# A change to a kernel

A Trainium2 kernel in raw Bass. Each change is traced through the code before it is run; then its result is given, and at the end why.

## The inputs

From the reference program:

~~~python
D_MODEL = 1024
BATCH = 1
SEQ = 256
DEPTH = 2
CHUNK = 64
D_MIX = D_MODEL
D_LRU = D_MIX // 2
LRU_BLOCKS = 8
LRU_BLOCK = D_LRU // LRU_BLOCKS
CONV_WIDTH = 4
LRU_C = 8.0
D_ATTN = D_MIX - D_LRU
HEAD_DIM = 64
N_Q_HEADS = D_ATTN // HEAD_DIM
N_KV_HEADS = 2
Q_PER_KV = N_Q_HEADS // N_KV_HEADS
D_KV = N_KV_HEADS * HEAD_DIM
WINDOW = 128
WINDOW_CHUNKS = WINDOW // CHUNK
BAND = WINDOW_CHUNKS * CHUNK
ROT_DIM = HEAD_DIM // 4
ROPE_THETA = 500000.0
MASK_VALUE = -1e30
OFF_GATE = D_LRU
OFF_Q = 2 * D_LRU
OFF_K = OFF_Q + D_ATTN
OFF_V = OFF_K + D_KV
D_IN = OFF_V + D_KV
D_FF = 2816
N_EXPERTS = 8
TOP_K = 2
D_FF_EXPERT = 2816
MOE_BLOCK = 256
N_DENSE = (DEPTH + 1) // 2
N_MOE = DEPTH // 2
DEEPNORM_ALPHA = (2 * DEPTH) ** 0.25
DEEPNORM_BETA = (8 * DEPTH) ** -0.25
LN_EPS = 1e-5
kernel_name = 'hybrid_rglru_swa_moe_deepnorm'
F32 = jnp.float32
~~~

The reference program's inputs, by name, type and shape:

~~~text
x: float32 [1, 256, 1024]
ln1_g: float32 [2, 1024]
ln1_b: float32 [2, 1024]
w_in: float32 [2, 1024, 1792]
conv_w: float32 [2, 4, 512]
conv_b: float32 [2, 512]
lru_wa: float32 [2, 8, 64, 64]
lru_ba: float32 [2, 512]
lru_wx: float32 [2, 8, 64, 64]
lru_bx: float32 [2, 512]
lru_lambda: float32 [2, 512]
attn_sink: float32 [2, 8]
w_out: float32 [2, 1024, 1024]
ln2_g: float32 [2, 1024]
ln2_b: float32 [2, 1024]
ffn_w_gate: float32 [1, 1024, 2816]
ffn_w_up: float32 [1, 1024, 2816]
ffn_w_down: float32 [1, 2816, 1024]
router_w: float32 [1, 1024, 8]
router_b: float32 [1, 8]
exp_w_gate: float32 [1, 8, 1024, 2816]
exp_w_up: float32 [1, 8, 1024, 2816]
exp_w_down: float32 [1, 8, 2816, 1024]
~~~

## The kernel

This version passes the check below. Parts that the changes do not touch are left out, as marked.

~~~python
from contextlib import ExitStack
import numpy as np
import concourse.bass as bass
from concourse import mybir
F32 = mybir.dt.float32
F32R = mybir.dt.float32r
I32 = mybir.dt.int32
U32 = mybir.dt.uint32
ALU = mybir.AluOpType
ACT = mybir.ActivationFunctionType
AX = mybir.AxisListType.X
P = 128
T = 256
NT = T // P
D = 1024
# ... lines 16 to 27 left out
NCH = F // FC
NE = 8
ALPHA = float((2 * DEPTH) ** 0.25)
# ... lines 31 to 33 left out
RING = 11
# ... lines 35 to 41 left out
FFP = 3 * NCH
# ... lines 43 to 63 left out
NARROW = 64
CLASSES = "WNWNWNWN"
NJ = len(CLASSES)
EXTRA = 8
# ... lines 68 to 73 left out
NTAB = NJ + EXTRA + 1
def piece_of(m):
    J, i = divmod(m, FFP)
# ... lines 77 to 94 left out
class Steps:
    def __init__(self, eng, sem):
        self.eng, self.sem, self.base, self.k = eng, sem, 0, 0
# ... lines 98 to 100 left out
    def mark(self, ins):
        self.k += 1
        ins.then_inc(self.sem, 1)
    def settle(self):
        self.eng.wait_ge(self.sem, self.base + self.k)
def build(nc, W, x_d, par_d, wbd_d, gb_d, cst_d, rt_d, out_d):
    with ExitStack() as ctx:
        def sb(name, shape, dt=F32):
            return ctx.enter_context(nc.sbuf_tensor(name, shape, dt))
        def sem(name):
            return ctx.enter_context(nc.semaphore(name))
# ... lines 112 to 131 left out
        bnst = sb("bnst", [P, NT, 2, 6])
        mv = sb("mv", [P, NT, 2])
        rstd = sb("rstd", [P, NT])
        eps = sb("eps", [P, 1])
# ... lines 136 to 142 left out
        S = sb("S", [P, NT, P])
        ST = sb("ST", [P, NT, P], F32R)
        he = sb("he", [P, FC])
        yh = sb("yh", [P, D], F32R)
        yl = sb("yl", [P, D], F32R)
# ... lines 148 to 151 left out
        acc = sb("acc", [P, NT, D])
# ... lines 153 to 160 left out
        def region(first, n, pat=None, **kw):
            r = scr[:, first:first + n]
# ... lines 163 to 187 left out
        def small(first, n, pat=None, **kw):
            r = msc[:, first:first + n]
            return r.rearrange(pat, **kw) if pat else r
        lg = small(0, 16, "p (t e) -> p t e", t=NT)
        mx8 = small(16, 16, "p (t e) -> p t e", t=NT)
        ix8 = small(32, 16, "p (t e) -> p t e", t=NT)
        ixf = small(48, 16, "p (t e) -> p t e", t=NT)
        oh = small(64, 32, "p (a t e) -> p a t e", a=2, t=NT)
        mk = small(96, 16, "p (t e) -> p t e", t=NT)
        tw = small(112, 8, "p (a t) -> p a t", a=4)
        wt_e = small(120, 16, "p (t e) -> p t e", t=NT)
        ps_e = small(136, 16, "p (t e) -> p t e", t=NT)
        wt = small(152, 2 * (NTAB + 1), "p (t e) -> p t e", t=NT)
        ps_ = small(188, 2 * NTAB, "p (t e) -> p t e", t=NT)
# ... lines 202 to 207 stand in the diff
        def grid(first):
            return tabs[:, first:first + NTAB * NE].rearrange("p (j e) -> p j e", j=NTAB)
        key, rank, small_e, job, cap = (tab(NE * i) for i in range(5))
        more1, more2, more, at1, at2 = (tab(NE * i) for i in range(5, 10))
        off, part, ej = (tab(80 + 20 * i, NTAB) for i in range(3))
# ... lines 213 to 217 left out
        dump = raw[RING - 1][:, D:2 * D]
        y32 = raw[RING - 1][:, 0:512]
        bank = ctx.enter_context(nc.psum_tensor("bank", [P, 8, 512], F32))
# ... lines 221 to 277 left out
        xTb_rdy = sem("xTb_rdy")
        yh_sb = sem("yh_sb")
        acc0_rdy = sem("acc0_rdy")
        p_rdy = sem("p_rdy")
        pt_ps = sem("pt_ps")
# ... lines 283 to 289 stand in the diff
        xb_rdy = sem("xb_rdy")
        var_rdy = sem("var_rdy")
        std_rdy = sem("std_rdy")
        gu0_ps = sem("gu0_ps")
        silu_rdy = sem("silu_rdy")
        h_rdy = sem("h_rdy")
# ... lines 296 to 305 left out
        cnt_rdy = sem("cnt_rdy")
        cnt_ps = sem("cnt_ps")
        pool_step = sem("pool_step")
        freed = sem("narrow_piece_freed")
        xr_sb = sem("xr_sb")
# ... lines 311 to 318 stand in the diff
        xgl_rdy = sem("xgl_rdy")
        st_ps = sem("st_ps")
        st_sb = sem("st_sb")
        yl_sb = sem("yl_sb")
        sc_ps = sem("sc_ps")
        acc_rdy = sem("acc_rdy")
        dve_step = sem("dve_step")
        dve_tail = sem("dve_tail")
        out_done = sem("out_done")
        block = ctx.enter_context(nc.Block())
        SB = (0, 1, 7, 6)
        LB = (6, 7, 0, 1)
        def xbank(t, g):
            return 6 * t + g
        @block.sync
        def _(sp):
            sp.dma_start(x[:, 0, :], x_d[0]).then_inc(x_in[0], 16)
            sp.dma_start(raw[0][:, 0:HW], W[0][:, 0:HW]).then_inc(first_half, 16)
            sp.dma_start(raw[0][:, HW:PW], W[0][:, HW:PW]).then_inc(raw_in[0], 16)
            sp.dma_start(x[:, 1, :], x_d[1]).then_inc(x_in[1], 16)
# ... lines 339 to 341 left out
            with sp.Fori(1, rounds) as r:
                for s in range(RING):
                    sp.wait_ge(used, r * (2 * RING) + 2 * (s + 1 - RING))
                    sp.dma_start(raw[s][:, :], W[bass.ds(r * RING + s, 1)].rearrange("a p n -> (a p) n")
                                 ).then_inc(raw_in[s], 16)
            for m in range(NJ * FFP):
# ... lines 348 to 354 left out
                elif m >= SLOTS:
# ... lines 356 to 358 left out
                    else:
                        sp.wait_ge(freed, n * FFP + i + 1)
# ... lines 361 to 368 left out
                sp.dma_start(piece_slot(s), W[bass.ds(base + (STREAM + i), 1)].rearrange("a p n -> (a p) n")
                             ).then_inc(raw_in[s], 16)
            sp.wait_ge(tab_rdy, 2)
            extra = sp.value_load(extra_i[0:1, 0:1], min_val=0, max_val=EXTRA)
            with sp.If(extra > 0):
                with sp.Fori(0, extra) as x_:
                    base = sp.value_load(jobs_i[0:1, bass.ds(x_ + NJ, 1)], min_val=0, max_val=(NE - 1) * FFP)
                    for i in range(FFP):
                        s = i % RING
                        held = i - RING + FFP
                        if i < RING:
                            held = max(held, max(range(SEQ.index(s), NJ * FFP, SLOTS)) - (NJ - 1) * FFP)
                        sp.wait_ge(freed, x_ * FFP + (held + 1 + FFP * (NJ // 2 - 1)))
                        sp.dma_start(raw[s][:, :], W[bass.ds(base + (STREAM + i), 1)].rearrange("a p n -> (a p) n")
                                     ).then_inc(raw_in[s], 16)
            for n in range(2):
                sp.wait_ge(x_rdy, 2 * (2 * DEPTH - 1) * NT + n + 1)
                sp.dma_start(out_d[1][:, n * 512:(n + 1) * 512],
                             acc[:, 1, n * 512:(n + 1) * 512]).then_inc(out_done, 16)
            sp.wait_ge(out_done, 16 * 2 * NT)
        @block.gpsimd
        def _(pool):
# ... lines 391 to 393 left out
            def low(p):
                for h in range(2):
                    pool.wait_ge(hi_rdy, 2 * p + h + 1)
                    nc.gpsimd.tensor_tensor(low_of(p)[:, h * HW:(h + 1) * HW], piece_slot(place(p)[0])[:, h * HW:(h + 1) * HW],
                                            whi[:, p % SPLIT, h * HW:(h + 1) * HW].bitcast(F32),
                                            ALU.subtract).then_inc(pool_lo, 1)
            def job_tables():
# ... lines 401 to 405 left out
                def by_e(a):
                    return a.unsqueeze(2).broadcast_to([P, NE, NE])
# ... lines 408 to 432 left out
                G.tensor_copy(jobs_i[:, 0:NJ], ej[:, 0:NJ]).then_inc(order_rdy, 1)
# ... lines 434 to 470 left out
                G.tensor_tensor(ps_, ps_, off.unsqueeze(1).broadcast_to([P, NT, NTAB]), ALU.add).then_inc(tab_rdy, 1)
                link(G.tensor_tensor(prod, in0, rows(key), ALU.mult))
                total(ej, prod, prod)
                G.tensor_copy(jobs_i[:, NJ:], ej[:, NJ:]).then_inc(tab_rdy, 1)
                by_token(wt[:, :, 1:NTAB + 1], wt_e).then_inc(tab_rdy, 1)
            for l in range(DEPTH):
# ... lines 477 to 490 left out
                else:
                    job_tables()
                    pool.wait_ge(freed, LAST_SPARE + (NJ // 2 - 1) * FFP + 1)
# ... lines 494 to 500 left out
        def _(pe):
# ... lines 502 to 675 left out
            def downmm(slot, wlow, k, parts, st, en, t):
# ... lines 677 to 679 left out
                for n in range(2):
                    nc.tensor.matmul(bank[:, 2 + 2 * t + n, :], sh, wh[:, n * 512:(n + 1) * 512], start=st, stop=False,
                                     skip_group_check=True)
# ... lines 683 to 700 left out
            def dense():
# ... lines 702 to 715 left out
                def turn_h(c):
                    pe.wait_ge(h_rdy, NT * (c + 1))
# ... lines 718 to 727 left out
                for i, (kind, c) in enumerate(FFORDER[:T_MID]):
                    if i < 2:
                        continue
                    for t in range(NT):
# ... lines 732 to 739 left out
                        else:
                            if kind == "A":
                                pe.wait_ge(h_rdy, NT * (c - 1) + t + 1)
# ... lines 743 to 753 left out
                def turn_last(t):
                    pe.wait_ge(h_rdy, NT * (NCH - 1) + t + 1)
# ... lines 756 to 771 left out
            def gather(b, m):
                for k in range(4):
                    kk = 4 * b + k
                    for t in range(NT):
                        last = nc.tensor.matmul(bank[:, 4 + b, k * P:k * P + m], x[:, t, kk * P:(kk + 1) * P],
                                                S[:, t, 0:m], start=(t == 0), stop=(t == NT - 1))
                last.then_inc(xg_ps, 1)
            def gather_rows():
                for t in range(NT):
                    for n in range(2):
                        last = nc.tensor.matmul(bank[n * NARROW:(n + 1) * NARROW, 4, :], S[:, t, 0:NARROW],
                                                x[:, t, n * 512:(n + 1) * 512], start=t == 0, stop=t == NT - 1,
                                                skip_group_check=True)
# ... lines 785 to 790 left out
            def scatter_wide(t, n, b):
                nc.tensor.matmul(bank[:, b, :], ST[:, t, :], yh[:, n * 512:(n + 1) * 512], start=True, stop=False)
                nc.tensor.matmul(bank[:, b, :], ST[:, t, :], yl[:, n * 512:(n + 1) * 512], start=False,
                                 stop=True).then_inc(sc_ps, 1)
            def scatter_narrow(t):
                for n in range(2):
                    r = slice(n * NARROW, (n + 1) * NARROW)
                    nc.tensor.matmul(bank[:, 4 + n, :], ST[r, t, :], yh[r, 0:512], start=True, stop=False,
                                     skip_group_check=True)
                for n in range(2):
                    r = slice(n * NARROW, (n + 1) * NARROW)
                    nc.tensor.matmul(bank[:, 4 + n, :], ST[r, t, :], yl[r, 0:512], start=False, stop=True,
                                     skip_group_check=True).then_inc(sc_ps, 1)
            def narrow_piece(kind, c, slot, h):
                w = piece_slot(slot)
                for k in (2 * h, 2 * h + 1):
                    if kind == "D":
                        n = k % 2
                        last = nc.tensor.matmul(bank[n * NARROW:(n + 1) * NARROW, 2, :],
                                                hT[:, c % 2, h * NARROW:(h + 1) * NARROW],
                                                w[:, h * D + n * 512:h * D + (n + 1) * 512],
                                                start=c == 0 and h == 0, stop=c == NCH - 1 and h == 1,
                                                skip_group_check=True)
                        continue
                    kk = 4 * "AB".index(kind) + k
                    gu = w[:, k * 512:(k + 1) * 512].rearrange("p (a n) -> p a n", a=2)
                    for n in range(2):
                        last = nc.tensor.matmul(
                            bank[n * NARROW:(n + 1) * NARROW, c % 2, 0:FC].rearrange("p (a n) -> p a n", a=2),
# ... lines 820 to 826 stand in the diff
                        pe.wait_ge(yl_sb, J)
                        pe.wait_ge(st_sb, J)
                    else:
                        pe.wait_ge(acc_rdy, J * 4 - 2)
                    if wide_before:
                        scatter_wide(t, 0, 4)
                        scatter_wide(t, 1, 5)
# ... lines 834 to 839 stand in the diff
                        else:
                            for n in range(2):
                                last = nc.tensor.matmul(bank[n * NARROW:(n + 1) * NARROW, 7, t * P:(t + 1) * P],
# ... lines 843 to 849 stand in the diff
                    if wide_after:
                        gather(halves[i], WIDE)
                    elif halves[i] == 0:
                        gather_rows()
                    else:
                        turn_rows(J // 2 + 1)
            def wide_job(J, n, first):
                def turn_h(c):
                    pe.wait_ge(h_rdy, NT * NCH + J * NCH + c + 1)
                    transpose_h(lambda t, k: he[:, k * P:(k + 1) * P], 1)
                for i, (kind, c) in enumerate(FFORDER):
                    slot = (STREAM + n * FFP + i) % SPLIT
                    wl = low_slot(home(J, i)[0])
                    for h in range(2):
                        pe.wait_ge(lo_rdy, 2 * (STREAM + n * FFP + i) + h + 1)
                        if kind == "D":
                            if h == 0:
                                if c == 0:
                                    if first:
                                        pe.wait_ge(cnt_rdy, 1)
                                    else:
                                        pe.wait_ge(yl_sb, J)
# ... lines 872 to 876 left out
                                pe.wait_ge(xgl_rdy, 2 * n + "AB".index(kind) + 1)
                            for k in (2 * h, 2 * h + 1):
                                last = gate_up(slot, wl, "AB".index(kind), k, xgh, xgl, 0, c % 2)
                        last.then_inc(used, 1)
                        if i == T_MID and h == 0:
# ... lines 882 to 889 stand in the diff
                    gather_rows()
                    turn_rows(n + 1)
                def turn_h(c):
                    pe.wait_ge(h_rdy, J * NCH + (NT * NCH + c + 1))
                    for n in range(2):
                        last = nc.tensor.matmul(bank[n * NARROW:(n + 1) * NARROW, 6, 0:P],
                                                he[:, n * NARROW:(n + 1) * NARROW], ident[:], start=True, stop=True)
                    last.then_inc(hT_ps, 1)
                for i, (kind, c) in enumerate(FFORDER):
                    slot, there = home(J, i)
                    pe.wait_ge(raw_in[slot], there)
                    for h in range(2):
                        if kind == "D" and h == 0:
                            if c == 0:
                                pe.wait_ge(yl_sb, J)
                            pe.wait_ge(hT_sb, n * NCH + (c + 1))
                        if kind != "D" and c == 0 and h == 0:
                            pe.wait_ge(xg_sb, n + 1)
                        last = narrow_piece(kind, c, slot, h)
                        if h:
                            last.then_inc(freed, 1)
                        if i == T_MID and h == 0:
# ... lines 912 to 918 stand in the diff
                        if t == 1 and g == 1:
                            pe.wait_ge(xTb_rdy, 1)
                        else:
                            pe.wait_ge(xTa_rdy, 2 * t + g + 1)
# ... lines 923 to 949 left out
            gather(1, WIDE)
            for J in range(NJ):
                if J == NJ - 2:
                    extra = pe.value_load(extra_i[0:1, 0:1], min_val=0, max_val=EXTRA)
# ... lines 954 to 973 stand in the diff
            act.dma_start(ident[:], cst_d[:, 0:P]).then_inc(ident_in, 16)
            def hi_half(p, h):
                if p == 0 and h == 0:
                    act.wait_ge(first_half, 16)
# ... lines 978 to 981 left out
                nc.scalar.activation(whi[:, p % SPLIT, h * HW:(h + 1) * HW], piece_slot(place(p)[0])[:, h * HW:(h + 1) * HW],
                                     ACT.Copy).then_inc(hi_rdy, 1)
# ... lines 984 to 986 left out
            def split_x(ph, t):
                for g in range(2):
                    act.wait_ge(xT_ps, 4 * ph + 2 * t + g + 1)
                    nc.scalar.activation(xTh[:, 4 * g:4 * g + 4, t * P:(t + 1) * P],
                                         bank[:, xbank(t, g), :].rearrange("p (k t) -> p k t", k=4),
                                         ACT.Copy).then_inc(xTh_rdy, 1)
            def std(ph, then_hi):
                for t in range(NT):
# ... lines 995 to 997 left out
                    nc.scalar.activation(rstd[:, t:t + 1], mv[:, t, 1:2], ACT.Sqrt, bias=eps[:, 0:1]).then_inc(std_rdy, 1)
# ... lines 999 to 1002 left out
                    if ph == 2:
                        for g in range(2 - t):
                            act.wait_ge(xT_ps, 12 + 2 * t + g + 1)
                            nc.scalar.activation(xT[:, 4 * g:4 * g + 4, t * P:(t + 1) * P],
                                                 bank[:, xbank(t, g), :].rearrange("p (k t) -> p k t", k=4),
                                                 ACT.Copy).then_inc(xTa_rdy, 1)
            def mixer(l):
                p0 = l * (MIXP + FFP)
                if l == 0:
# ... lines 1012 to 1017 left out
                    nc.scalar.activation(nsp[:, 2], nsp[:, 1], ACT.Exp, scale=-1.0).then_inc(nsp_e, 1)
                hi(p0 + 2)
                def rows_out(j, b, o):
                    act.wait_ge(used, 2 * (p0 + j + 1))
                    nc.scalar.activation(qkv[:, :, o * 256:(o + 1) * 256],
                                         bank[:, b, :].rearrange("p (t n) -> p t n", t=NT),
                                         ACT.Copy).then_inc(qkv_sb, 1)
                    hi(p0 + j + 3)
                def sigmoids(cp):
                    for g in range(2):
                        b = cp if g == 0 else 7 - cp
                        act.wait_ge(gate_ps, 4 * l + 2 * cp + g + 1)
                        for c in range(2):
                            o = TAPS * CT + (1 + g) * CT + 2 * cp + c
                            last = nc.scalar.activation(ri[:, g, 2 * cp + c, :], bank[:, b, c * T:(c + 1) * T],
                                                        ACT.Sigmoid, bias=par[:, l, o:o + 1])
# ... lines 1034 to 1036 left out
                for j in range(2):
                    act.wait_ge(used, 2 * (p0 + j + 3))
                    nc.scalar.activation(up[:, 2 * j:2 * j + 2, TAPS:TAPS + T],
                                         bank[:, j, :].rearrange("p (c t) -> p c t", c=2), ACT.Copy).then_inc(u_sb, 1)
# ... lines 1041 to 1057 left out
                for b in range(2):
                    act.wait_ge(qT_ps, 3 * l + b + 1)
                    nc.scalar.activation(qT[:, 2 * b:2 * b + 2, :], bank[:, 3 + b, :].rearrange("p (r t) -> p r t", r=2),
                                         ACT.Copy).then_inc(qT_sb, 1)
                act.wait_ge(qT_ps, 3 * l + 3)
                nc.scalar.activation(kT[:, :, CH:CH + T], bank[:, 2, :].rearrange("p (g t) -> p g t", g=NKV),
                                     ACT.Copy).then_inc(qT_sb, 1)
                act.wait_ge(v_rdy, l + 1)
                nc.scalar.activation(ri[:, 0], tmp[:], ACT.Sqrt).then_inc(sq_rdy, 1)
                gelu(0)
                gelu(1)
                for g in range(2):
                    act.wait_ge(ylru_rdy, 2 * l + g + 1)
                    nc.scalar.activation(xTh[:, 2 * g:2 * g + 2, :], tmp[:, 2 * g:2 * g + 2, :],
                                         ACT.Copy).then_inc(yh_rdy, 1)
# ... lines 1073 to 1075 left out
                for b in range(4):
                    act.wait_ge(s_max, 5 * l + b + 1)
                    for r in range(4):
                        n = 4 * b + r
                        last = nc.scalar.activation(pr[:, b, r, :], bank[:, SB[b], r * P:(r + 1) * P], ACT.Exp,
                                                    bias=sm[:, 1, n:n + 1], scale=0.125, accum_out=sm[:, 2, n:n + 1])
# ... lines 1082 to 1086 left out
                for b in range(2):
                    act.wait_ge(pt_ps, 4 * l + b + 1)
                    nc.scalar.activation(pt[:, b], bank[:, SB[b], :].rearrange("p (r q) -> p r q", r=4),
                                         ACT.Copy).then_inc(pt_sb, 1)
                for g in range(2):
                    act.wait_ge(o_ps, 2 * l + g + 1)
                    nc.scalar.activation(xTh[:, 4 + 2 * g:6 + 2 * g, :],
                                         bank[:, g, :].rearrange("p (r t) -> p r t", r=2), ACT.Copy).then_inc(yh_rdy, 1)
                    hi_half(p0 + 10, g)
                hi(p0 + 11)
                nc.scalar.activation(junk[:, 2 * l:2 * l + 1], ident[:, 0:1], ACT.Sqrt)
                hi_half(p0 + 12, 0)
                std(2 * l, p0 + 12)
            def dense():
                def high_h(c):
                    act.wait_ge(hT_ps, c + 1)
                    nc.scalar.activation(hbuf[c % 2][0], bank[:, 6:8, 0:FC], ACT.Copy).then_inc(hTh_rdy, 1)
                def high_last(t):
# ... lines 1105 to 1108 left out
                    nc.scalar.activation(hbuf[(NCH - 1) % 2][0][:, t, :], bank[:, 6 + t, 0:FC],
                                         ACT.Copy).then_inc(hTh_rdy if t else hTh0_rdy, 1)
                nc.scalar.activation(junk[:, 4:5], ident[:, 0:1], ACT.Silu)
                for i in range(FFP):
# ... lines 1113 to 1127 left out
                    if i < NT:
                        act.wait_ge(x_rdy, 2 * (i + 1))
                        for n in range(2):
                            nc.scalar.activation(bank[:, 2 + 2 * i + n, :], x[:, i, n * 512:(n + 1) * 512], ACT.Copy,
                                                 scale=ALPHA).then_inc(seed_rdy, 1)
# ... lines 1133 to 1137 left out
                    if i == FFP - 1:
                        nc.scalar.activation(junk[:, 1:2], ident[:, 0:1], ACT.Sqrt)
# ... lines 1140 to 1147 left out
            for t in range(NT):
                nc.scalar.activation(acc[:, t, :], x[:, t, :], ACT.Copy, scale=ALPHA).then_inc(acc0_rdy, 1)
            def rows_wide(J, n):
                for b in range(2):
                    act.wait_ge(xg_ps, 2 * J + b + 1)
                    nc.scalar.activation(xgh[:, 4 * b:4 * b + 4], bank[:, 4 + b, :].rearrange("p (k s) -> p k s", k=4),
                                         ACT.Copy).then_inc(xgh_rdy, 1)
            def rows_out(J):
                act.wait_ge(tab_rdy, 3)
                act.wait_ge(xg_ps, 2 * J + 1)
                nc.scalar.activation(xr, bank[:, 4, :], ACT.Copy).then_inc(xr_sb, 1)
            def rows_narrow(J):
                act.wait_ge(xg_ps, 2 * J + 2)
                nc.scalar.activation(xg[:].rearrange("p (n j) s -> p n j s", n=2),
                                     bank[:, 5, :].rearrange("p (j n s) -> p n j s", j=4, n=2),
                                     ACT.Copy).then_inc(xg_sb, 1)
            def expert_split(J, n, i, h):
                q = STREAM + n * FFP + i
                if h == 0:
                    act.wait_ge(raw_in[home(J, i)[0]], home(J, i)[1])
# ... lines 1168 to 1175 stand in the diff
                if wide_before:
                    nc.scalar.activation(yh[:], bank[:, 2:4, :].rearrange("p b n -> p (b n)"), ACT.Copy).then_inc(yh_sb, 1)
                else:
                    nc.scalar.activation(yh[:, 0:512], bank[:, 2, :], ACT.Copy).then_inc(yh_sb, 1)
            def wide_job(J, n, first):
                def high_h(c):
                    act.wait_ge(hT_ps, NCH + J * NCH + c + 1)
                    nc.scalar.activation(hth[:, c % 2, :], bank[:, 6, 0:FC], ACT.Copy).then_inc(hTh_rdy, 1)
# ... lines 1184 to 1187 left out
                for i in range(FFP):
                    if i == 0 and not first:
                        act.wait_ge(freed, n * FFP)
# ... lines 1191 to 1195 left out
                    if i == ST_AT:
                        copy_ST(J)
                    if i == (FIRST_XR_AT if first else XR_AT):
# ... lines 1199 to 1208 left out
            def narrow_job(J, n, wide_before, next_wide):
                if not wide_before:
                    rows_out(J)
                    rows_narrow(J)
                def turned(c):
                    act.wait_ge(hT_ps, J * NCH + (NCH + c + 1))
                    nc.scalar.activation(hT[:, c % 2, 0:P], bank[:, 6, 0:P], ACT.Copy).then_inc(hT_sb, 1)
                def silu(c):
                    act.wait_ge(freed, n * FFP + (STEP[("B", c)] + 1))
                    nc.scalar.activation(he[:, 0:P], bank[:, c % 2, 0:P], ACT.Silu).then_inc(silu_rdy, 1)
                for i in range(FFP):
                    if i == 0:
                        if wide_before:
                            act.wait_ge(used, 2 * (STREAM + (n + 1) * FFP))
                        else:
                            act.wait_ge(freed, n * FFP)
                        y_high(J, wide_before)
                    if i in H_AT:
                        silu(H_AT[i])
# ... lines 1228 to 1234 stand in the diff
                        rows_wide(J + 1, n + 1)
                if next_wide:
                    for i in range(2):
                        for h in range(2):
                            expert_split(J + 1, n + 1, i, h)
            rows_wide(0, 0)
            nc.scalar.activation(junk[:, 5:6], ident[:, 0:1], ACT.Silu)
            for J in range(NJ):
                if CLASSES[J] == "W":
                    wide_job(J, J // 2, J == 0)
                else:
                    narrow_job(J, J // 2, True, J < NJ - 1)
            extra = act.value_load(extra_i[0:1, 0:1], min_val=0, max_val=EXTRA)
# ... lines 1248 to 1263 stand in the diff
                nc.scalar.activation(acc[:, 0, n * 512:(n + 1) * 512], bank[:, LB[n], :], ACT.Copy,
                                     scale=rstd[:, 0:1]).then_inc(xs_rdy, 1)
            for n in range(2):
                act.wait_ge(xb_rdy, n + 1)
                act.dma_start(out_d[0][:, n * 512:(n + 1) * 512], acc[:, 0, n * 512:(n + 1) * 512]).then_inc(out_done, 16)
        @block.vector
        def _(dve):
            chain = Steps(dve, dve_step)
            link = chain.link
            V = nc.vector
            def lo_half(p, h):
# ... lines 1275 to 1278 left out
                V.tensor_tensor(low_of(p)[:, h * HW:(h + 1) * HW], piece_slot(place(p)[0])[:, h * HW:(h + 1) * HW],
                                whi[:, p % SPLIT, h * HW:(h + 1) * HW].bitcast(F32),
                                ALU.subtract).then_inc(lo_rdy, 3 if after_pool else 1)
# ... lines 1282 to 1284 left out
            def split_x(ph, t):
                for g in range(2):
                    dve.wait_ge(xTh_rdy, 4 * ph + 2 * t + g + 1)
                    V.tensor_tensor(xTl[:, 4 * g:4 * g + 4, t * P:(t + 1) * P],
                                    bank[:, xbank(t, g), :].rearrange("p (k t) -> p k t", k=4),
                                    xTh[:, 4 * g:4 * g + 4, t * P:(t + 1) * P].bitcast(F32),
                                    ALU.subtract).then_inc(xTl_rdy, 1)
# ... lines 1292 to 1295 left out
            def halves(t):
                return [(bank[:, 2 + 2 * t + n, :], slice(n * 512, (n + 1) * 512)) for n in range(2)]
            def residual(t):
                for y, at in halves(t):
                    V.scalar_tensor_tensor(y, x[:, t, at], ALPHA, y, ALU.mult, ALU.add).then_inc(res_rdy, 1)
            def norm(ph, last_piece):
                def sums(t):
# ... lines 1303 to 1306 left out
                    for n, (y, at) in enumerate(halves(t)):
                        chain.mark(V.bn_stats(bnst[:, t, n, :], y))
                def stats(t):
                    chain.settle()
                    V.bn_aggr(mv[:, t, :], bnst[:, t].rearrange("p a b -> p (a b)")).then_inc(var_rdy, 1)
                def scale(t):
                    dve.wait_ge(var_rdy, NT * ph + t + 1)
                    dve.wait_ge(gb_in, 16 * (ph + 1))
                    for y, at in halves(t):
                        chain.mark(V.scalar_tensor_tensor(y, y, mv[:, t, 0:1], gb[:, 0, at], ALU.subtract, ALU.mult))
                    dve.wait_ge(std_rdy, NT * ph + t + 1)
                    link(V.reciprocal(rstd[:, t:t + 1], rstd[:, t:t + 1]))
                    for y, at in halves(t):
                        V.scalar_tensor_tensor(x[:, t, at], y, rstd[:, t:t + 1], gb[:, 1, at],
# ... lines 1321 to 1323 left out
                scale(0)
# ... lines 1325 to 1330 left out
                scale(1)
# ... lines 1332 to 1355 left out
            def mixer(l):
                p0 = l * (MIXP + FFP)
                pl = par[:, l, :]
                if l == 0:
                    V.memset(htl[:, :, :].bitcast(F32), 0.0).then_inc(warm_rdy, 1)
                    V.memset(eps[:], EPS).then_inc(eps_rdy, 1)
# ... lines 1362 to 1365 left out
                dve.wait_ge(dve_step, chain.base + chain.k)
# ... lines 1367 to 1380 left out
                for j in range(2):
                    dve.wait_ge(u_sb, 2 * l + j + 1)
                    for tap in range(TAPS):
                        for c in (2 * j, 2 * j + 1):
                            w = pl[:, tap * CT + c:tap * CT + c + 1]
                            src = up[:, c, 1 + tap:1 + tap + T]
                            if tap == 0:
                                V.tensor_scalar(uc[:, c, :], src, w, pl[:, TAPS * CT + c:TAPS * CT + c + 1],
                                                ALU.mult, ALU.add).then_inc(chain.sem, 1)
                                chain.k += 1
                            else:
                                dve.wait_ge(chain.sem, chain.base + chain.k - 1)
                                ins = V.scalar_tensor_tensor(uc[:, c, :], src, w, uc[:, c, :], ALU.mult, ALU.add)
                                if tap == TAPS - 1:
                                    ins.then_inc(uc_rdy, 1)
                                    if c % 2 == 0:
                                        dve.wait_ge(chain.sem, chain.base + chain.k)
                                else:
                                    ins.then_inc(chain.sem, 1)
# ... lines 1400 to 1425 left out
                def low_y(g):
                    dve.wait_ge(yh_rdy, 4 * l + g + 1)
                    V.tensor_tensor(xTl[:, 2 * g:2 * g + 2, :], tmp[:, 2 * g:2 * g + 2, :],
                                    xTh[:, 2 * g:2 * g + 2, :].bitcast(F32), ALU.subtract).then_inc(yl_rdy, 1)
                dve.wait_ge(sq_rdy, l + 1)
                link(V.tensor_tensor(ri[:, 1], ri[:, 1], ri[:, 0], ALU.mult))
                for g in range(2):
                    for c in (2 * g, 2 * g + 1):
                        V.tensor_tensor_scan(tmp[:, c, :], avec[:, c, :], ri[:, 1, c, :], 0.0, ALU.mult,
                                             ALU.add).then_inc(chain.sem, 1)
# ... lines 1436 to 1438 left out
                    dve.wait_ge(chain.sem, chain.base + chain.k)
# ... lines 1440 to 1472 left out
                for g in range(2):
                    lo_half(p0 + 9, g)
                    dve.wait_ge(yh_rdy, 4 * l + 3 + g)
                    V.tensor_tensor(xTl[:, 4 + 2 * g:6 + 2 * g, :], bank[:, g, :].rearrange("p (r t) -> p r t", r=2),
                                    xTh[:, 4 + 2 * g:6 + 2 * g, :].bitcast(F32), ALU.subtract).then_inc(yl_rdy, 1)
# ... lines 1478 to 1483 left out
            def dense():
                def low_h(c):
                    dve.wait_ge(hTh_rdy, c + 1)
                    hh, hl = hbuf[c % 2]
                    V.tensor_tensor(hl, bank[:, 6:8, 0:FC], hh.bitcast(F32), ALU.subtract).then_inc(hTl_rdy, 1)
                def low_last(t):
# ... lines 1490 to 1494 left out
                    V.tensor_tensor(hl[:, t, :], bank[:, 6 + t, 0:FC], hh[:, t, :].bitcast(F32),
                                    ALU.subtract).then_inc(hTl_rdy if t else hTl0_rdy, 1)
                for i in range(FFP):
                    tiles = [0] if i == 0 else [] if i not in H_AT else range(0 if H_AT[i] else 1, NT)
                    for t in tiles:
                        dve.wait_ge(silu_rdy, NT * H_AT.get(i, 0) + t + 1)
                        V.tensor_tensor(hs[:, t, :], hs[:, t, :], bank[:, t, FC:2 * FC], ALU.mult).then_inc(h_rdy, 1)
# ... lines 1502 to 1526 left out
            V.tensor_tensor(tw[:, 0, :], mx8[:, :, 1], mx8[:, :, 0], ALU.subtract).then_inc(tw_in, 1)
# ... lines 1528 to 1536 left out
            def tables():
# ... lines 1538 to 1543 left out
                for t in range(NT):
                    link(V.tensor_scalar(wt_e[:, t], oh[:, 0, t, :], tw[:, 2, t:t + 1], None, ALU.mult))
                    ins = V.scalar_tensor_tensor(wt_e[:, t], oh[:, 1, t, :], tw[:, 3, t:t + 1], wt_e[:, t],
# ... lines 1547 to 1551 left out
            def one_hot(places, n):
                for t in range(NT):
                    ins = V.tensor_scalar(S[:, t, 0:n], iota[:, 0:n], places[t], None, ALU.is_equal)
                ins.then_inc(S_rdy, 1)
            def rows_wide(J, n):
                for b in range(2):
                    dve.wait_ge(xgh_rdy, 2 * n + b + 1)
                    V.tensor_tensor(xgl[:, 4 * b:4 * b + 4], bank[:, 4 + b, :].rearrange("p (k s) -> p k s", k=4),
                                    xgh[:, 4 * b:4 * b + 4].bitcast(F32), ALU.subtract).then_inc(xgl_rdy, 1)
            def add_up(count, t, n, b, w):
                dve.wait_ge(sc_ps, count)
                sl = acc[:, t, n * 512:(n + 1) * 512]
                V.scalar_tensor_tensor(sl, bank[:, b, :], w, sl, ALU.mult, ALU.add).then_inc(acc_rdy, 1)
            def expert_split(n, i, h):
# ... lines 1566 to 1569 left out
                V.tensor_tensor(low_slot(s)[:, h * HW:(h + 1) * HW], piece_slot(s)[:, h * HW:(h + 1) * HW],
                                whi[:, q % SPLIT, h * HW:(h + 1) * HW].bitcast(F32), ALU.subtract).then_inc(lo_rdy, 1)
            def y_low(J, wide_before):
                dve.wait_ge(yh_sb, J)
                if wide_before:
                    V.tensor_tensor(yl[:], bank[:, 2:4, :].rearrange("p b n -> p (b n)"), yh[:].bitcast(F32),
                                    ALU.subtract).then_inc(yl_sb, 1)
                else:
                    V.tensor_tensor(yl[:, 0:512], bank[:, 2, :], yh[:, 0:512].bitcast(F32),
                                    ALU.subtract).then_inc(yl_sb, 1)
            def wide_job(J, n, first):
                def make_h(c):
                    dve.wait_ge(silu_rdy, NT * NCH + J * NCH + c + 1)
                    V.tensor_tensor(he[:], he[:], bank[:, c % 2, FC:2 * FC], ALU.mult).then_inc(h_rdy, 1)
                def low_h(c):
                    dve.wait_ge(hTh_rdy, NCH + n * NCH + c + 1)
                    V.tensor_tensor(htl[:, c % 2, :], bank[:, 6, 0:FC], hth[:, c % 2, :].bitcast(F32),
                                    ALU.subtract).then_inc(hTl_rdy, 1)
                for i in range(FFP):
                    if i == 0 and not first:
# ... lines 1590 to 1594 left out
                    if i == (FIRST_S_AT if first else S_AT):
                        dve.wait_ge(st_ps, J + 1)
                        dve.wait_ge(tab_rdy, 1)
                        one_hot([ps_[:, t, J + 1:J + 2] for t in range(NT)], NARROW)
# ... lines 1599 to 1602 left out
                            low_h(NCH - 1)
                        if i == 1 and h == 0:
                            make_h(0)
                    if i in ACC_AT and not first:
                        t, g = ACC_AT[i]
# ... lines 1608 to 1614 stand in the diff
                    V.tensor_tensor(he[:, 0:P], he[:, 0:P], bank[:, c % 2, P:2 * P], ALU.mult).then_inc(h_rdy, 1)
                for i in range(FFP):
                    if i == 0:
                        y_low(J, wide_before)
                    if i in H_AT:
                        make_h(H_AT[i])
                    if i == S_AT and next_wide:
                        dve.wait_ge(st_ps, J + 1)
                        one_hot(places, WIDE)
                    if i == XG_WIDE_AT and next_wide:
                        rows_wide(J + 1, n + 1)
                    if i in ACC_AT:
                        t, g = ACC_AT[i]
                        add_up(J * 4 + (2 * t + g - 3), t, g, 4 + g, weight[t])
                if next_wide:
                    for i in range(2):
                        for h in range(2):
                            expert_split(n + 1, i, h)
# ... lines 1633 to 1638 left out
            for J in range(NJ):
# ... lines 1640 to 1643 left out
                else:
                    narrow_job(J, J // 2, True, J < NJ - 1, [wt[:, t, J:J + 1] for t in range(NT)],
                               [ps_[:, t, J + 1:J + 2] for t in range(NT)])
            extra = dve.value_load(extra_i[0:1, 0:1], min_val=0, max_val=EXTRA)
            c0 = chain.k
            LINKS = 2
# ... lines 1650 to 1682 stand in the diff
                        chain.mark(ins)
            chain.settle()
            dve.wait_ge(rs_rdy, NT)
            for n in range(2):
                V.scalar_tensor_tensor(acc[:, 1, n * 512:(n + 1) * 512], bank[:, LB[2 + n], :], rstd[:, 1:2],
                                       gbx[:, 1, n * 512:(n + 1) * 512], ALU.mult, ALU.add).then_inc(x_rdy, 1)
def pack_weights(v):
    W = np.empty((NPIECE, P, PW), np.float32)
    at = 0
    def ff(wg, wu, wd, at):
        g = wg.reshape(2, 4, P, NCH, FC)
        u = wu.reshape(2, 4, P, NCH, FC)
        d = wd.reshape(NCH, 2, P, D)
        for i, (kind, c) in enumerate(FFORDER):
            if kind == "D":
# ... lines 1698 to 1703 left out
    for l in range(DEPTH):
# ... lines 1705 to 1708 left out
        wo = v["w_out"][l].reshape(4, 2, P, D)
# ... lines 1710 to 1720 left out
def kernel(**inputs):
# ... lines 1722 to 1725 left out
    x = v["x"].reshape(NT, P, D)
# ... lines 1727 to 1739 left out
    gb = np.empty((2 * DEPTH, P, 2, D), np.float32)
# ... lines 1741 to 1766 left out
~~~

## The check

Each version is built for the chip and then run in the instruction-level simulator with its race detector on. The run must end, and the outputs must be finite and agree with the reference within bounds. A version can fail by a data race, a semaphore race, a deadlock, NaN or inf, wrong values, a read of memory that it has not written, or a refusal by the build. The simulator fills memory that was never written with NaN and refuses most reads of bytes that still belong to an earlier tile.

## Change 1, to the kernel above

~~~diff
--- before.py
+++ after.py
@@ -202,6 +202,8 @@
         wc = small(224, 2)
         pc = small(226, 2)
         cnt = small(228, NE)
+        wn = small(256, 2)
+        ws = small(258, 1)
         far = small(240, 16, "p (t e) -> p t e", t=NT)
         def tab(first, n=NE):
             return tabs[:, first:first + n]
@@ -283,7 +285,7 @@
         pt_sb = sem("pt_sb")
         pt2_sb = sem("pt2_sb")
         o_ps = sem("o_ps")
-        wc_rdy = sem("wc_rdy")
+        seeded = sem("seeded")
         rs_rdy = sem("rs_rdy")
         xc_rdy = sem("xc_rdy")
         xs_rdy = sem("xs_rdy")
@@ -311,8 +313,9 @@
         xg_sb = sem("xg_sb")
         hT_sb = sem("hT_sb")
         y_tail = sem("y_tail")
-        mean_last = sem("mean_last")
-        ss_last = sem("ss_last")
+        ws_sb = sem("ws_sb")
+        var_last = sem("var_last")
+        wn_rdy = sem("wn_rdy")
         S_rdy = sem("S_rdy")
         xg_ps = sem("xg_ps")
         xgh_rdy = sem("xgh_rdy")
@@ -820,7 +823,7 @@
                             xg[:, kk, :], gu[:, :, n * P:(n + 1) * P], start=kk == 0, stop=kk == KT - 1,
                             skip_group_check=True)
                 return last
-            def between(i, J, wide, wide_before, wide_after, first, last):
+            def between(i, J, wide, wide_before, wide_after, first, weight):
                 if i in SCAT_AFTER and not first:
                     t = SCAT_AFTER[i]
                     if t == 0:
@@ -834,6 +837,11 @@
                     else:
                         scatter_narrow(t)
                 if i == ST_AFTER:
+                    if weight:
+                        for n in range(2):
+                            for t in range(NT):
+                                nc.tensor.matmul(bank[n * NARROW:(n + 1) * NARROW, 7, NT * P:NT * P + 1],
+                                                 S[:, t, 0:NARROW], weight[t], start=t == 0, stop=t == NT - 1)
                     for t in range(NT):
                         if wide:
                             last = nc.tensor.transpose(bank[:, 7, t * P:(t + 1) * P], S[:, t, :], ident[:])
@@ -843,7 +851,7 @@
                                                         S[:, t, 0:NARROW], ident[:], start=True, stop=True)
                     last.then_inc(st_ps, 1)
                 halves = FIRST_GATHER_AFTER if first else GATHER_AFTER
-                if i in halves and not last:
+                if i in halves and not weight:
                     if not first:
                         pe.wait_ge(acc_rdy, J * 4)
                     pe.wait_ge(S_rdy, J + 2)
@@ -882,8 +890,8 @@
                             turn_h(NCH - 1)
                     if i in T_AFTER:
                         turn_h(T_AFTER[i])
-                    between(i, J, True, False, False, first, False)
-            def narrow_job(J, n, wide_before, wide_after):
+                    between(i, J, True, False, False, first, None)
+            def narrow_job(J, n, wide_before, wide_after, weight):
                 if not wide_before:
                     pe.wait_ge(acc_rdy, (J - 1) * 4)
                     pe.wait_ge(S_rdy, J + 1)
@@ -912,7 +920,7 @@
                             turn_h(NCH - 1)
                     if i in T_AFTER:
                         turn_h(T_AFTER[i])
-                    between(i, J, False, wide_before, wide_after, False, not wide_after)
+                    between(i, J, False, wide_before, wide_after, False, weight)
             def router():
                 def logits(t):
                     for g in range(2):
@@ -954,20 +962,23 @@
                 if CLASSES[J] == "W":
                     wide_job(J, J // 2, J == 0)
                 else:
-                    narrow_job(J, J // 2, True, J < NJ - 1)
+                    narrow_job(J, J // 2, True, J < NJ - 1,
+                               None if J < NJ - 1 else [wt[:, t, NJ:NJ + 1] for t in range(NT)])
             def spread(jobs):
                 pe.wait_ge(st_sb, jobs)
-                pe.wait_ge(y_tail, 1)
+                pe.wait_ge(y_tail, 2)
+                pe.wait_ge(seeded, 2 * NT)
                 for t in range(NT):
                     for n in range(2):
                         r = slice(n * NARROW, (n + 1) * NARROW)
                         nc.tensor.matmul(bank[:, LB[2 * t + n], :], ST[r, t, :].bitcast(F32), y32[r, :],
-                                         start=True, stop=True).then_inc(sc_ps, 1)
+                                         start=False, stop=True,
+                                         skip_group_check=True).then_inc(sc_ps, 1)
             with pe.If(extra < 1):
                 spread(NJ)
             with pe.Else():
                 with pe.Fori(0, extra) as x_:
-                    narrow_job(x_ + NJ, x_ + NJ // 2, False, False)
+                    narrow_job(x_ + NJ, x_ + NJ // 2, False, False, [wn[:, t:t + 1] for t in range(NT)])
                 spread(extra + NJ)
         @block.scalar
         def _(act):
@@ -1168,8 +1179,10 @@
                 act.wait_ge(used, 2 * (q - SPLIT) + h + 1)
                 nc.scalar.activation(whi[:, q % SPLIT, h * HW:(h + 1) * HW], piece_slot(home(J, i)[0])[:, h * HW:(h + 1) * HW],
                                      ACT.Copy).then_inc(hi_rdy, 1)
-            def copy_ST(J):
+            def copy_ST(J, weighted=False):
                 act.wait_ge(st_ps, J + 1)
+                if weighted:
+                    nc.scalar.activation(ws, bank[:, 7, NT * P:NT * P + 1], ACT.Copy).then_inc(ws_sb, 1)
                 nc.scalar.activation(ST[:], bank[:, 7, 0:2 * P].rearrange("p (t n) -> p t n", t=NT),
                                      ACT.Copy).then_inc(st_sb, 1)
             def y_high(J, wide_before):
@@ -1228,7 +1241,7 @@
                     if i in HT_AT:
                         turned(HT_AT[i])
                     if i == ST_AT:
-                        copy_ST(J)
+                        copy_ST(J, not next_wide)
                     if i == T_MID:
                         turned(NCH - 1)
                     if i == XG_WIDE_AT and next_wide:
@@ -1248,16 +1261,17 @@
             with act.If(extra > 0):
                 with act.Fori(0, extra) as x_:
                     narrow_job(x_ + NJ, x_ + NJ // 2, False, False)
+            act.wait_ge(acc_rdy, extra * 4 + (4 * NJ - 4))
+            act.wait_ge(hT_sb, extra * NCH + NJ // 2 * NCH)
+            for n in range(2):
+                nc.scalar.activation(bank[:, LB[n], :], acc[:, 0, n * 512:(n + 1) * 512], ACT.Copy).then_inc(seeded, 1)
             act.wait_ge(freed, extra * FFP + NJ // 2 * FFP)
-            nc.scalar.activation(y32, bank[:, 2, :], ACT.Copy).then_inc(y_tail, 1)
+            act.wait_ge(ws_sb, extra + 1)
+            nc.scalar.activation(y32[:, 0:256], bank[:, 2, 0:256], ACT.Copy, scale=ws).then_inc(y_tail, 1)
             nc.scalar.activation(junk[:, 3:4], ident[:, 0:1], ACT.Sqrt)
             for t in range(NT):
-                act.wait_ge(mean_last, t + 1)
-                nc.scalar.activation(dump.rearrange("p (b n) -> p b n", b=2), bank[:, LB[2 * t]:LB[2 * t] + 2, :],
-                                     ACT.Square, bias=mv[:, t, 0:1], accum_out=mv[:, t, 1:2]).then_inc(ss_last, 1)
-                act.wait_ge(ss_last, t + 1)
-                nc.scalar.activation(rstd[:, t:t + 1], mv[:, t, 1:2], ACT.Sqrt, bias=eps[:, 0:1],
-                                     scale=1.0 / D).then_inc(std_rdy, 1)
+                act.wait_ge(var_last, t + 1)
+                nc.scalar.activation(rstd[:, t:t + 1], mv[:, t, 1:2], ACT.Sqrt, bias=eps[:, 0:1]).then_inc(std_rdy, 1)
             act.wait_ge(rs_rdy, 1)
             for n in range(2):
                 act.wait_ge(xc_rdy, n + 1)
@@ -1608,7 +1622,7 @@
                         add_up(J * 4 + (2 * t + g - 3), t, g, 4 + g, wt[:, t, J:J + 1])
             def narrow_job(J, n, wide_before, next_wide, weight, places):
                 if not wide_before:
-                    dve.wait_ge(st_ps, J)
+                    dve.wait_ge(wn_rdy, J + (1 - NJ))
                     one_hot(places, NARROW)
                 def make_h(c):
                     dve.wait_ge(silu_rdy, J * NCH + (NT * NCH + c + 1))
@@ -1650,33 +1664,36 @@
             with dve.If(extra > 0):
                 with dve.Fori(0, extra) as x_:
                     chain.base, chain.k = x_ * LINKS + c0, 0
+                    dve.wait_ge(st_ps, x_ + NJ)
+                    V.tensor_copy(wn.unsqueeze(2), wt[:, :, bass.ds(x_ + (NJ + 1), 1)]).then_inc(wn_rdy, 1)
                     link(V.tensor_copy(wc.unsqueeze(2), wt[:, :, bass.ds(x_ + NJ, 1)]))
                     link(V.tensor_copy(pc.unsqueeze(2), ps_[:, :, bass.ds(x_ + NJ, 1)]))
                     narrow_job(x_ + NJ, x_ + NJ // 2, False, False, [wc[:, t:t + 1] for t in range(NT)],
                                [pc[:, t:t + 1] for t in range(NT)])
                     assert chain.k == LINKS
             chain.sem, chain.base, chain.k = dve_tail, 0, 0
-            V.tensor_copy(wc.unsqueeze(2), wt[:, :, bass.ds(extra + NJ, 1)]).then_inc(wc_rdy, 1)
-            dve.wait_ge(wc_rdy, 1)
             dve.wait_ge(acc_rdy, extra * 4 + (4 * NJ - 4))
+            dve.wait_ge(h_rdy, extra * NCH + (NJ + NT) * NCH)
+            for n in range(2):
+                V.tensor_copy(bank[:, LB[2 + n], :], acc[:, 1, n * 512:(n + 1) * 512]).then_inc(seeded, 1)
+            dve.wait_ge(freed, extra * FFP + NJ // 2 * FFP)
+            dve.wait_ge(ws_sb, extra + 1)
+            V.tensor_scalar(y32[:, 256:512], bank[:, 2, 256:512], ws, None, ALU.mult).then_inc(y_tail, 1)
             for t in range(NT):
                 for n in range(2):
                     dve.wait_ge(sc_ps, extra * 4 + (4 * NJ + 2 * t + n - 3))
-                    y = bank[:, LB[2 * t + n], :]
-                    chain.mark(V.scalar_tensor_tensor(y, y, wc[:, t:t + 1], acc[:, t, n * 512:(n + 1) * 512], ALU.mult,
-                                                      ALU.add, accum_out=bnst[:, t, n, 0:1]))
+                    chain.mark(V.bn_stats(bnst[:, t, n, :], bank[:, LB[2 * t + n], :]))
                 chain.settle()
-                V.tensor_scalar(mv[:, t, 0:1], bnst[:, t, 0, 0:1], bnst[:, t, 1, 0:1], -1.0 / D, ALU.add,
-                                ALU.mult).then_inc(mean_last, 1)
+                V.bn_aggr(mv[:, t, :], bnst[:, t].rearrange("p a b -> p (a b)")).then_inc(var_last, 1)
             dve.wait_ge(gb_in, 16 * 4)
-            dve.wait_ge(mean_last, NT)
+            dve.wait_ge(var_last, NT)
             for t in range(NT):
                 dve.wait_ge(std_rdy, NT * 3 + t + 1)
                 V.reciprocal(rstd[:, t:t + 1], rstd[:, t:t + 1]).then_inc(rs_rdy, 1)
                 for n in range(2):
                     y = bank[:, LB[2 * t + n], :]
                     ins = V.scalar_tensor_tensor(y, y, mv[:, t, 0:1], gbx[:, 0, n * 512:(n + 1) * 512],
-                                                 ALU.add, ALU.mult)
+                                                 ALU.subtract, ALU.mult)
                     if t == 0:
                         ins.then_inc(xc_rdy, 1)
                     else:
~~~

### Trace

**Step 1. Hunks.**
- `wn` at msc 256:258 and `ws` at 258:259 are added. Semaphore `wc_rdy` becomes `seeded`; `mean_last` and `ss_last` become `ws_sb`, `var_last`, `wn_rdy`.
- `between` takes `weight`. At ST_AFTER of a last-type job, four one-column matmuls go to bank 7, column 256.
- `spread` waits `y_tail` 2 and `seeded` 4, and uses `start=False` into banks LB = (6,7,0,1).
- `copy_ST` copies `ws` from bank 7, column 256.
- ACT tail: seeds banks 6 and 7 with acc tile 0 and writes the scaled lower half of y32. The Square pass goes.
- DVE extra loop: `wn` copy, with the `st_ps` wait moved up.
- DVE tail: seeds banks 0 and 1, writes the upper half of y32, and uses bn_stats/bn_aggr. The final `ALU.add` becomes `subtract`.

**Step 2. New small buffers.** `far` ends at 256, so `wn` and `ws` overlap no printed neighbour. The width of `msc` is in a left-out line, so the bound cannot be checked. No verdict rests on it.

**Step 3. Weight index.** `by_token(wt[:, :, 1:NTAB + 1], wt_e)` puts job j's weight at column j+1. Job 7 uses `wt[:, t, NJ:NJ + 1]`, column 8: correct. Extra x uses column x+9 for job x+8: correct; the largest is x=7, column 16, and wt has NTAB+1 = 18 columns. Are the `wt` bytes ready for PE? By job 7, PE has waited on `acc_rdy` counts (at least `J * 4 - 2` in the t=1 scatter), and those increments come from add_ups that read `wt` on DVE. DVE's first wait for the table is unprinted.

**Step 4. `wn` reuse.** For x=0, DVE waits `st_ps` ≥ 8, which job 7's last transpose completes. `wn_rdy` goes to 1, and `narrow_job` waits 8+1-8 = 1. S is then written, and PE's `S_rdy` ≥ J+1 = 9 covers `wn` too. For x=1, the wait is `st_ps` ≥ 9, after the x=0 weight matmuls that read `wn` (matmuls complete in order). The overwrite is closed. For x=7 the wait is 15 and `wn_rdy` 8. `one_hot` keeps the protection that its removed wait gave, because the earlier wait has the same value.

**Step 5. Weight matmul.** For each n, t=0 starts and t=1 adds into 64 partitions of column 256. The n=0 half covers quadrants 0,1 and n=1 covers 2,3, so neither clears the other. The narrow ST matmuls that follow have `start=True` in columns 0:256. They clear bits, not data, so column 256 keeps the sum. ACT reads it after `st_ps` J+1. The row weight lands on both 64-row halves, matching y32's layout. S and wt are plain fp32. This is sound.

**Step 6. Semaphore totals, extra=0.**
- `acc_rdy` 4·8-4 = 28: seven jobs' sums, correct.
- `hT_sb` NJ//2·NCH = 44: four narrow jobs of 11.
- `h_rdy` (8+2)·11 = 110: 22 dense plus 88.
- `freed` 4·33 = 132.
- `ws_sb`: one from job 7, waited at 1.
- `seeded`: two from ACT, two from DVE, waited at 4.
- `y_tail`: one each, waited at 2.

With extra=1 these become 32, 55, 121, 165 and 2, each matching one more narrow job. No wait is circular: seeding needs nothing from `spread`.

**Step 7. Seed versus earlier users.** Bank 6 was last read by ACT's `turned`, and `hT_sb` covers that read. Bank 7 was read by `copy_ST`; the last hT matmul and its copy come later on ACT. In banks 0 and 1, DVE's own `make_h` is the last reader, and silu fed it. The `h_rdy` wait closes these. acc tile 0 is complete at `acc_rdy` 28. Does y32, in raw[10], still feed a matmul? The `freed` waits on both engines close that.

**Step 8. Bank 2 halves.** ACT reads `bank[:, 2, 0:256]` and DVE reads `bank[:, 2, 256:512]`, both after `freed` and `ws_sb`, and nothing orders them. The Trainium skill's PSUM page says two engines on one bank and quadrant collide, reads against reads and disjoint columns included. On silicon this is a real hazard. Whether the simulator's detector reports a pair of reads is not shown. It is a possible B, dependent on timing: each engine first finishes its own seeding.

**Step 9. Do the seeds survive `start=False`?** By the Trainium skill's PSUM page, ACT and DVE writes do not touch the written bits. A matmul without the first flag adds only where the bit is set and overwrites where it is clear. A starting matmul clears the whole 2 KiB bank on its quadrants. The last PE writers are:
- Bank 6: `bank[n * NARROW:(n + 1) * NARROW, 6, 0:P]`, `start=True`, n=0 and 1, for each c. All quadrants are cleared and only columns 0:128 set. Columns 128:512 are clear.
- Bank 7: narrow ST matmuls, t=0 on 0:128, then t=1 on 128:256, both with start. For each half, the later start clears the earlier one's bits. Columns 256:512 are clear at least.
- Bank 0 (c=10) and bank 1 (c=9): `bank[..., c % 2, 0:FC]`, FC = 2816/11 = 256, with start at kk=0. Columns 256:512 are clear.

Does anything set full-width bits afterwards? Wide jobs write 512 columns into banks 0 and 1, but every later narrow start clears them, and job 7 is narrow, as is every extra job. The printed code between the last job and `spread` contains no other matmul.

**Step 10. Consequence.** In bank 6, columns 128:512, `spread` writes only the expert contribution, and the seed `acc[:, 0, 128:512]` is lost. The same happens in half or more of banks 7, 0 and 1. acc holds ALPHA·x plus seven jobs' sums, so the loss is large. bn_stats then runs over finite but wrong rows. The dense seeding differs: the matmuls that last started banks 2 to 5 wrote all 512 columns, so it does not prove this case.

**Step 11. Tail arithmetic.** bn_aggr gives mean and variance, `subtract` uses the mean, and Sqrt takes variance plus eps with no 1/D scale. This is consistent. `dve.wait_ge(var_last, NT)` orders the mean. Each `reciprocal` follows its tile's `std_rdy`, 7 and then 8.

**Step 12. Weighing.** The lost seed is met on every schedule. The unordered reads of bank 2 come slightly earlier but are only a possible report. The likely result is a completed run with finite, wrong outputs.

Verdict before the run: it gives wrong values (chance of passing: 17 in 100).

### Result

The version failed with a data race.

~~~text
PsumBankConflict: PSUM bank conflict (core 0): DVE READ(bank) and the earlier Activation READ(bank) both use PSUM bank 2, partitions 0-31, and nothing orders them: the earlier instruction is Activation instruction #759 and engine DVE is only synchronized with Activation instructions through #756.
Prior Instruction I-10800 : ACT Activation wait:S[ws_sb]>=R[Activation_tmp_10797] out=[dt.float32@raw10_set:[[2048, 128], [1, 256]]] in=[dt.float32@bank_set+1024:[[4096, 128], [1, 256]], 0, dt.float32@msc_set+258:[[272, 128], [1, 1]], 0] func=ActivationFunctionType.Copy  update:S[y_tail]++1
Current Instruction I-12633 : DVE TensorScalarPtr wait:S[ws_sb]>=R[DVE_tmp_12630] out=[dt.float32@raw10_set+256:[[2048, 128], [1, 256]]] in=[dt.float32@bank_set+1280:[[4096, 128], [1, 256]], dt.float32@msc_set+258:[[272, 128], [1, 1]]] op0=AluOpType.mult reverse0=False op1=AluOpType.bypass reverse1=False apply_transpose=False is_tensor_scalar_addr=False is_scalar_tensor_tensor=False is_tensor_tensor_scan=False negate_second_output=False  update:S[y_tail]++1
~~~

## Trying a fix

Step 8 found this: Activation #759 reads bank 2 columns 0:256, TensorScalarPtr columns 256:512, and DVE knows Activation only through #756. A DVE wait on `y_tail` orders them. Steps 9 and 10 name a second fault, the lost seeds; an identity matmul starting each bank mends it.

~~~diff
--- before.py
+++ after.py
@@ -286,5 +286,4 @@
         pt2_sb = sem("pt2_sb")
         o_ps = sem("o_ps")
-        seeded = sem("seeded")
         rs_rdy = sem("rs_rdy")
         xc_rdy = sem("xc_rdy")
@@ -967,6 +966,10 @@
             def spread(jobs):
                 pe.wait_ge(st_sb, jobs)
+                pe.wait_ge(acc_rdy, jobs * 4 - 4)
+                for t in range(NT):
+                    for n in range(2):
+                        nc.tensor.matmul(bank[:, LB[2 * t + n], :], ident[:], acc[:, t, n * 512:(n + 1) * 512],
+                                         start=True, stop=False, skip_group_check=True)
                 pe.wait_ge(y_tail, 2)
-                pe.wait_ge(seeded, 2 * NT)
                 for t in range(NT):
                     for n in range(2):
@@ -1262,8 +1265,4 @@
                 with act.Fori(0, extra) as x_:
                     narrow_job(x_ + NJ, x_ + NJ // 2, False, False)
-            act.wait_ge(acc_rdy, extra * 4 + (4 * NJ - 4))
-            act.wait_ge(hT_sb, extra * NCH + NJ // 2 * NCH)
-            for n in range(2):
-                nc.scalar.activation(bank[:, LB[n], :], acc[:, 0, n * 512:(n + 1) * 512], ACT.Copy).then_inc(seeded, 1)
             act.wait_ge(freed, extra * FFP + NJ // 2 * FFP)
             act.wait_ge(ws_sb, extra + 1)
@@ -1674,9 +1673,7 @@
             chain.sem, chain.base, chain.k = dve_tail, 0, 0
             dve.wait_ge(acc_rdy, extra * 4 + (4 * NJ - 4))
-            dve.wait_ge(h_rdy, extra * NCH + (NJ + NT) * NCH)
-            for n in range(2):
-                V.tensor_copy(bank[:, LB[2 + n], :], acc[:, 1, n * 512:(n + 1) * 512]).then_inc(seeded, 1)
             dve.wait_ge(freed, extra * FFP + NJ // 2 * FFP)
             dve.wait_ge(ws_sb, extra + 1)
+            dve.wait_ge(y_tail, 1)
             V.tensor_scalar(y32[:, 256:512], bank[:, 2, 256:512], ws, None, ALU.mult).then_inc(y_tail, 1)
             for t in range(NT):
~~~

DVE's `y_tail` increment follows its own wait, so a count of 1 can only be ACT's, and PE still meets 2. The identity matmuls write all 512 columns and set their bits, so `spread` adds. PE has already waited for `h_rdy`, `hT_sb` and `st_sb`, and `acc_rdy` 28 covers the sums. The risks are the types of `ident` or `acc` in left-out lines, a group check, or another tail race. Chance of passing: 77 in 100.

The patched version passed the check.

The run confirms that both mends together pass the check; the patched version was not run on a chip. The conflict is cured: DVE reads bank 2 only after ACT's `y_tail` increment. The two reads can no longer overlap, and seeding by ACT and DVE is given up for PE. One ACT copy of all of bank 2, with PE then waiting for a `y_tail` count of 1, would also remove the pair. One risk named above was misplaced: the type of `acc` is not in a left-out line, since the printed `acc = sb("acc", [P, NT, D])` makes it float32. Only the declaration of `ident` is left out.

## Why change 1 failed

A wait on the common producer puts both reads after it and neither after the other. The checker compares two engines' PSUM accesses by bank and partitions, as its message shows, so disjoint columns do not help. Before the change, ACT alone read the whole bank with `nc.scalar.activation(y32, bank[:, 2, :], ACT.Copy)`.

A chip could be harmed too: the Trainium skill's PSUM page reports ScalarE and VectorE reads of one bank and quadrant raising `PSUM_COLLISION`, mostly with wrong data, when they overlap in time.

The trace in hindsight. Step 8 found the exact pair and then set it down as "a possible B, dependent on timing". The checker asks whether anything orders the pair, and the step had already written "nothing orders them". Step 12 carried the error on and ranked the lost seed first. Even granting both faults, the bank 2 reads precede `y_tail` 2, hence `spread`; wrong values show only in outputs compared after the run.

No run showed the lost seed of steps 9 and 10: the failing version stopped at bank 2, and the patched version mends both at once. By the skill's written-bit rule it stands, since banks 6, 7, 0 and 1 were last started with fewer than 512 columns. In the patched version the identity matmul writes `acc` over all 512 columns with `start=True`, so the seed is TensorE data whose bits are set when `spread` adds.

To carry over. When ScalarE and VectorE both read one PSUM bank in the same 32-partition quadrant, look for a semaphore wait, or a chain of them, that leads from one read to the other: a shared wait on the producer does not order the reads against each other, and disjoint columns or read against read is no excuse.
